# A change to a kernel

A Trainium2 kernel in Tile. Each change is traced through the code before it is run; then its result is given, and at the end why.

## The inputs

From the reference program:

~~~python
D_MODEL = 1024
BATCH = 1
SEQ = 512
DEPTH = 1
CONV_A_CH = 512
CONV_A_WIDTH = 31
CONV_A_LN_EPS = 1e-5
RWKV_HEADS = 8
RWKV_HEAD = 64
RWKV_DIM = RWKV_HEADS * RWKV_HEAD
LORA_W = 64
LORA_A = 64
LORA_G = 128
RWKV_GN_EPS = 64e-5
LRU_DIM = 1024
LRU_HEADS = 8
LRU_BLOCK = LRU_DIM // LRU_HEADS
LRU_CONV = 4
LRU_C = 8.0
N_EXPERTS = 64
TOP_K = 8
N_GROUPS = 8
TOPK_GROUPS = 4
EXPERT_FF = 256
SHARED_FF = 256
ROUTED_SCALE = 2.5
MOE_BLOCK = 128
NORM_EPS = 1e-6
N_BRANCH = 3
N_MOD = 6
COLS_A = 2 * CONV_A_CH
COLS_B = 3 * RWKV_DIM + LORA_W + LORA_A + LORA_G
COLS_C = 2 * LRU_DIM
COLS_G = N_BRANCH * D_MODEL
IN_COLS = COLS_A + COLS_B + COLS_C + COLS_G
MIX_SPLITS = (COLS_A, COLS_A + COLS_B, COLS_A + COLS_B + COLS_C)
RWKV_SPLITS = (RWKV_DIM, 2 * RWKV_DIM, 3 * RWKV_DIM, 3 * RWKV_DIM + LORA_W,
               3 * RWKV_DIM + LORA_W + LORA_A)
kernel_name = 'adaln_hybrid_conv_rwkv7_rglru_moe'
~~~

The reference program's inputs, by name, type and shape:

~~~text
x: float32 [1, 512, 1024]
c: float32 [1, 1024]
ada_w: float32 [1, 1024, 6144]
ada_b: float32 [1, 6144]
norm1: float32 [1, 1024]
norm2: float32 [1, 1024]
w_in: float32 [1, 1024, 7936]
conv_a_w: float32 [1, 31, 512]
conv_a_b: float32 [1, 512]
ln_a_g: float32 [1, 512]
ln_a_b: float32 [1, 512]
proj_a: float32 [1, 512, 1024]
mu_b: float32 [1, 1792]
w0: float32 [1, 512]
w_up: float32 [1, 64, 512]
a0: float32 [1, 512]
a_up: float32 [1, 64, 512]
g_up: float32 [1, 128, 512]
k_k: float32 [1, 512]
k_a: float32 [1, 512]
r_k: float32 [1, 8, 64]
gn_b_g: float32 [1, 512]
gn_b_b: float32 [1, 512]
proj_b: float32 [1, 512, 1024]
conv_c_w: float32 [1, 4, 1024]
conv_c_b: float32 [1, 1024]
lru_wa: float32 [1, 8, 128, 128]
lru_ba: float32 [1, 1024]
lru_wx: float32 [1, 8, 128, 128]
lru_bx: float32 [1, 1024]
lru_lambda: float32 [1, 1024]
proj_c: float32 [1, 1024, 1024]
w_out: float32 [1, 1024, 1024]
router_w: float32 [1, 1024, 64]
router_bias: float32 [1, 64]
exp_w1: float32 [1, 64, 1024, 256]
exp_w3: float32 [1, 64, 1024, 256]
exp_w2: float32 [1, 64, 256, 1024]
sh_w1: float32 [1, 1024, 256]
sh_w3: float32 [1, 1024, 256]
sh_w2: float32 [1, 256, 1024]
final_norm: float32 [1024]
~~~

## The kernel

This version passes the check below. Parts that the changes do not touch are left out, as marked.

~~~python
import math
from contextlib import ExitStack
import concourse.bass as bass
import concourse.tile as tile
from concourse import mybir
from concourse.bass import ds
from concourse._compat import with_exitstack
F32 = mybir.dt.float32
F32R = mybir.dt.float32r
BF = mybir.dt.bfloat16
I32 = mybir.dt.int32
AF = mybir.ActivationFunctionType
OP = mybir.AluOpType
AX = mybir.AxisListType
PSUM = bass.MemoryType.PSUM
DRAM = bass.MemoryType.DRAM
IOA = bass.IndirectOffsetOnAxis
P = 128
D = 1024
S = 512
KT = D // P
TT = S // P
CH = 64
NCH = S // CH
E = 64
RW0, CV0, LR0, GT0 = 1024, 0, 2816, 4864
DEC = math.exp(-0.5)
NORM_EPS = 1e-6
@with_exitstack
def trunk(ctx, tc, x, c, ada_w, ada_b, norm1, norm2, w_in, conv_a_w, conv_a_b, ln_a_g, ln_a_b,
# ... lines 31 to 35 left out
    V, A, G, T = nc.vector, nc.scalar, nc.gpsimd, nc.tensor
# ... lines 37 to 39 left out
    keep = ctx.enter_context(tc.tile_pool(name="keep", bufs=1))
    dram = ctx.enter_context(tc.tile_pool(name="dram", bufs=1, space=DRAM))
    def split(hi, lo, src, lo_engine=None):
        A.activation(hi, src, AF.Copy)
        (lo_engine or V).tensor_tensor(lo, src, hi.bitcast(F32), op=OP.subtract)
    def mm3(ps, l, r, first, last):
        T.matmul(ps, l[0], r[0], start=first, stop=False)
        T.matmul(ps, l[1], r[0], start=False, stop=False)
        T.matmul(ps, l[0], r[1], start=False, stop=last)
    iota = keep.tile([P, P], F32, name="iota")
    G.iota(iota, pattern=[[1, P]], base=0, channel_multiplier=0, allow_small_or_imprecise_dtypes=True)
    iop = keep.tile([P, 1], F32, name="iop")
    G.iota(iop, pattern=[[0, 1]], base=0, channel_multiplier=1, allow_small_or_imprecise_dtypes=True)
    ident = keep.tile([P, P], F32, name="ident")
    V.tensor_scalar(ident, iota, iop, None, op0=OP.is_equal)
    ones = keep.tile([P, P], F32, name="ones")
    V.memset(ones, 1.0)
    mhalf = keep.tile([P, 1], F32, name="mhalf")
    V.memset(mhalf, -0.5)
    def rsq(t):
        return G.tensor_tensor(t, t, mhalf.to_broadcast(list(t.shape)), op=OP.pow)
    def rsqw(t):
        A.activation(t, t, AF.Sqrt)
        V.reciprocal(t, t)
    modr = dram.tile([4, D], F32, name="modr")
    h2d = dram.tile([S, D], F32, name="h2d")
    acc, acc2 = (dram.tile([S, D], F32, name=n) for n in ("acc", "acc2"))
    table = dram.tile([P * 4 * E, 2], F32, name="table")
    rawst = ctx.enter_context(ExitStack())
    rawp = rawst.enter_context(tc.tile_pool(name="rawp", bufs=1))
    mix = ctx.enter_context(ExitStack())
    wp = mix.enter_context(tc.tile_pool(name="wp", bufs=1))
    zst = ExitStack()
    psi_close = ExitStack()
    psi = psi_close.enter_context(tc.tile_pool(name="psi", bufs=1, space=PSUM))
    big = zst.enter_context(tc.tile_pool(name="big", bufs=1))
    par, off = big.tile([P, 3, P], F32, name="par"), {}
    hT = (big.tile([P, KT, S], F32R, name="hT_hi"), big.tile([P, KT, S], F32R, name="hT_lo"))
# ... lines 78 to 82 left out
    at = 0
# ... lines 84 to 89 left out
    def col(name, i=0):
        o = off[name] + i
        return par[:, o // P, o % P:o % P + 1]
    def cols(name, n):
        o = off[name]
        return par[:, o // P, o % P:o % P + n]
    wi = w_in.rearrange("(k p) n -> p k n", p=P)
    def load_w(parts, pool=None, bufs=2, hi_on=None):
        raw = rawp.tile([P, KT, 256], F32, name="w_raw", bufs=2)
# ... lines 99 to 104 left out
        for h in range(2):
            hi = (pool or wp).tile([P, KT, P], F32R, name="w_hi", bufs=bufs)
            lo = (pool or wp).tile([P, KT, P], F32R, name="w_lo", bufs=bufs)
# ... lines 108 to 115 left out
    PSI = 2
    def in_tile(w):
        ps = psi.tile([P, S], F32, name="ps_in", bufs=PSI)
        for k in range(KT):
            mm3(ps, (w[0][:, k], w[1][:, k]), (hT[0][:, k], hT[1][:, k]), k == 0, k == KT - 1)
        return ps
    def in_cols(col0, hi_on=None):
        w = load_w([wi[:, :, col0:col0 + 256]], hi_on=hi_on)
        return in_tile(w[0]), in_tile(w[1])
    def pair(pool, n, name):
        return pool.tile([P, n, S], F32R, name=name + "_hi"), pool.tile([P, n, S], F32R, name=name + "_lo")
    psf_close = ExitStack()
    psf = psf_close.enter_context(tc.tile_pool(name="psf", bufs=1, space=PSUM))
    st0 = ExitStack()
    sp = st0.enter_context(tc.tile_pool(name="start", bufs=1))
    ps0 = st0.enter_context(tc.tile_pool(name="ps0", bufs=1, space=PSUM))
    cond = keep.tile([P, KT], F32, name="cond")
    A.dma_start(cond, c.rearrange("o (p k) -> p (o k)", p=P))
    A.activation(cond, cond, AF.Silu)
    xt = sp.tile([P, TT, D], F32, name="xt")
    for t in range(TT):
        nc.sync.dma_start(xt[:, t], x[t * P:(t + 1) * P])
    prow = sp.tile([P, 3, P], F32, name="prow")
    V.memset(prow, 0.0)
    def load_params(lo, hi, queue):
        for name, ap, n in plist[lo:hi]:
            o = off[name]
            queue.dma_start(prow[o % P:o % P + n, o // P], ap.rearrange("l (r q) -> (l r) q", q=P))
# ... lines 144 to 147 left out
    for i in range(4):
        a = sp.tile([P, KT, 2, 256], F32, name="ada", bufs=3)
# ... lines 150 to 156 left out
    first = [(w, (psf if i > 1 else psi).tile([P, S], F32, name="ps_in", bufs=2)) for i, w in enumerate(first)]
    pp, pm = ps0.tile([P, 3, P], F32, name="pp"), ps0.tile([P, 4, 2, 2], F32, name="pm")
    def params(i):
        T.transpose(pp[:, i], prow[:, i], ident)
        V.tensor_copy(par[:, i], pp[:, i])
    params(0)
    ss = sp.tile([P, TT], F32, name="ss")
    xnT = sp.tile([P, KT, S], F32, name="xnT")
# ... lines 165 to 174 left out
    for k in range(KT):
        pt = ps0.tile([P, S], F32, name="pt", bufs=2)
# ... lines 177 to 179 left out
    md = sp.tile([P, 4, 2, 2], F32, name="md")
# ... lines 181 to 183 left out
    def modulate(i):
        nonlocal last_acc
        acc1 = sp.tile([P, 2, 256], F32, name="acc1", bufs=2)
# ... lines 187 to 196 left out
    def project(i):
        for j in range(2):
            k = 2 * i + j
            hf = sp.tile([P, S], F32, name="hf", bufs=2)
            A.activation(hf, xnT[:, k], AF.Identity, bias=md[:, i, 0, j:j + 1], scale=md[:, i, 1, j:j + 1])
            with tc.issue_after(last_acc.ins):
                split(hT[0][:, k], hT[1][:, k], hf)
        for w, ps in first:
            for k in (2 * i, 2 * i + 1):
                mm3(ps, (w[0][:, k], w[1][:, k]), (hT[0][:, k], hT[1][:, k]), k == 0, k == KT - 1)
# ... lines 207 to 213 left out
    omu = big.tile([P, 14], F32, name="omu")
    V.tensor_scalar(omu, cols("mu", 14), -1.0, 1.0, op0=OP.mult, op1=OP.add)
    def shifted(ps, i, name, pool, bufs=1):
        t = pool.tile([P, S], F32, name=name, bufs=bufs)
        A.activation(t, ps, AF.Copy, scale=omu[:, i:i + 1])
        V.scalar_tensor_tensor(t[:, 1:], ps[:, :S - 1], col("mu", i), t[:, 1:], op0=OP.mult, op1=OP.add)
        return t
    pl = [ps for _, ps in first]
    xwa = shifted(pl[0], 12, "xwa", big)
    xg = shifted(pl[1], 13, "xg", big)
    A.activation(xwa[:CH], xwa[:CH], AF.Tanh)
    A.activation(xg, xg, AF.Tanh, scale=0.5)
    V.tensor_scalar(xg, xg, 0.5, 0.5, op0=OP.mult, op1=OP.add)
    st0.close()
    zd = dram.tile([16, P, S], F32, name="zd")
    gd = dram.tile([24, P, S], F32, name="gd")
    rst = ExitStack()
    rp = rst.enter_context(tc.tile_pool(name="rp", bufs=1))
    cst = ExitStack()
    lp = cst.enter_context(tc.tile_pool(name="lp", bufs=1))
    cp = lp
    tcol = iota[:, :CH]
    srow = rp.tile([P, 1], F32, name="srow")
    V.tensor_scalar(srow, iop, 63.5, -64.0, op0=OP.is_gt, op1=OP.mult)
    V.tensor_tensor(srow, srow, iop, op=OP.add)
    mask = rp.tile([P, 2, CH], F32, name="mask")
    V.tensor_scalar(mask[:, 0], tcol, srow, None, op0=OP.is_gt)
    V.tensor_scalar(mask[:, 1], tcol, srow, None, op0=OP.is_ge)
    lev = rp.tile([P, 6, CH], BF, name="lev")
    lw = rp.tile([P, 8, CH], I32, name="lw", tag="br", bufs=2)
    li, si, l2, s2 = (lw[:, i] for i in range(4))
    la = rp.tile([P, CH], BF, name="la")
# ... lines 246 to 248 left out
        V.tensor_scalar(l2, li, m, None, op0=OP.logical_shift_right)
        V.tensor_scalar(s2, si, m, None, op0=OP.logical_shift_right)
        V.tensor_tensor(lev[:, m], l2, s2, op=OP.is_gt)
        V.tensor_scalar(l2, l2, 1, None, op0=OP.logical_shift_right)
        V.tensor_scalar(s2, s2, 1, None, op0=OP.logical_shift_right)
        V.tensor_tensor(la, l2, s2, op=OP.is_equal)
        V.tensor_tensor(lev[:, m], lev[:, m], la, op=OP.mult)
    bones = rp.tile([P, P], F32, name="bones")
# ... lines 257 to 259 left out
    cmean = rp.tile([P, P], F32, name="cmean")
    V.scalar_tensor_tensor(cmean, bones, -1.0 / CH, ident, op0=OP.mult, op1=OP.add)
    smask = rp.tile([P, S // 2], BF, name="smask")
    V.memset(smask, 1.0)
    V.memset(smask.rearrange("p (c t) -> p c t", t=CH)[:, :, 0:1], 0.0)
    lora = rp.tile([P, 2, 512], F32, name="lora")
# ... lines 266 to 268 left out
    hcol = rp.tile([P, 16], F32, name="hcol")
# ... lines 270 to 272 left out
    hsel, hmean = rp.tile([P, 2], F32, name="hsel"), rp.tile([P, 2], F32, name="hmean")
# ... lines 274 to 281 left out
    psr = rst.enter_context(tc.tile_pool(name="psr", bufs=1, space=PSUM))
    psl = rst.enter_context(tc.tile_pool(name="psl", bufs=1, space=PSUM))
    def rkv(j):
        for nm, base, i0 in (("k", 512, 4), ("r", 0, 0), ("v", 1024, 8)):
            if (nm, 2 * j) in kr:
                continue
            p2 = in_cols(RW0 + base + j * 256)
            for h in range(2):
                kr[nm, 2 * j + h] = shifted(p2[h], i0 + 2 * j + h, nm, rp, 4)
    UC = 4
    US = UC * CH
    HQ = (slice(0, CH), slice(CH, P))
    identc = rp.tile([P, CH], F32, name="identc")
    V.tensor_tensor(identc, ident[:, :CH], ident[:, CH:], op=OP.add)
    state = {}
    def chunked(t):
        return t.rearrange("p (c t) -> p c t", c=UC)
    def over(t, n=UC):
        return t[:, None].to_broadcast([t.shape[0], n, *t.shape[1:]])
    def bank(n=512):
        return psl.tile([P, 512], F32, name="ps_u", bufs=2)[:, :n]
    class Heads:
        def __init__(s, n=CH, base=None, at=0):
            s.t, s.at, s.n = base.t if base else psr.tile([P, 2, 512], F32, name="ps_r", bufs=2), at, n
        def view(s, h, i=None):
            if i is None:
                return s.t[HQ[h], h, s.at:s.at + UC * s.n].rearrange("p (c t) -> p c t", c=UC)
            return s.t[HQ[h], h, s.at + i * s.n:s.at + (i + 1) * s.n]
        def mm(s, *lr, one=None):
            for i in range(UC) if one is None else (one,):
                for h, q in enumerate(HQ):
                    for j, (l, r) in enumerate(lr):
                        l_, r_ = (a[q, i] if one is None else a[q] for a in (l, r))
                        T.matmul(s.view(h, i), l_, r_, start=j == 0, stop=j == len(lr) - 1)
            return s
        def turn(s, src):
            for i in range(UC):
                for h, q in enumerate(HQ):
                    T.matmul(s.view(h, i), src[q, i], identc[q], start=True, stop=True)
            return s
        def out(s, fn):
            for h, q in enumerate(HQ):
                fn(q, s.view(h))
    def head_power(sq, sel, v, op, power):
# ... lines 326 to 328 left out
        h4 = rp.tile([P, 2, 2], F32, name="h4", bufs=2)
        V.tensor_scalar(h4, ps, v, None, op0=op)
        power(h4)
        hb = rp.tile([P, 2, P], F32, name="hb")
# ... lines 333 to 337 left out
    def unit(c, hf):
# ... lines 339 to 342 left out
        ew = rp.tile([P, 6, US], F32, name="ew", bufs=2)
# ... lines 344 to 350 left out
        V.tensor_scalar(sg, sg, 0.5, 0.5, op0=OP.mult, op1=OP.add)
        V.tensor_tensor_scan(L, smask, sg, 0.0, op0=OP.mult, op1=OP.add)
        V.tensor_tensor(sg, L, sg, op=OP.subtract)
        A.activation(eL, L, AF.Exp, scale=-DEC)
        A.activation(sg, sg, AF.Exp, scale=-DEC)
        A.activation(eN, L, AF.Exp, scale=DEC)
        dc = rp.tile([P, UC], F32, name="dc", bufs=2)
        V.tensor_copy(dc, chunked(eL)[:, :, CH - 1])
        yield
        A.activation(sq, k, AF.Square, scale=kkc)
        inverse = head_power(sq, hsel, 1e-24, OP.max, lambda t: V.reciprocal(t, t))
        yield
        zq = rp.tile([P, UC, 2, CH], F32, name="zq", bufs=2)
        V.scalar_tensor_tensor(zq[:, :, 0], chunked(k), kkc, chunked(sg), op0=OP.mult, op1=OP.mult)
        V.tensor_tensor(zq[:, :, 1], chunked(r), chunked(eL), op=OP.mult)
        A.activation(kp, a, AF.Identity, scale=hcol[:, 8 + c:9 + c], bias=hcol[:, 12 + c:13 + c])
        V.tensor_tensor(kp, kp, k, op=OP.mult)
        V.scalar_tensor_tensor(b, a, 1.0, inverse, op0=OP.add, op1=OP.mult)
        V.scalar_tensor_tensor(sq, k, kkc, eN, op0=OP.mult, op1=OP.mult)
        V.scalar_tensor_tensor(b, b, 0.5, sq, op0=OP.mult, op1=OP.mult)
        yield
        V.tensor_tensor(eN, kp, eN, op=OP.mult)
        bc, kc = chunked(b), chunked(eN)
        zt = rp.tile([P, UC, 3, CH], F32, name="zt", bufs=2)
        bt = rp.tile([P, UC, 4, CH], F32, name="bt", bufs=2)
        at = rp.tile([P, UC, 2, CH], F32, name="at", bufs=2)
# ... lines 377 to 395 left out
        T.matmul(ps, bones, sq, start=True, stop=True)
        bon = rp.tile([P, US], F32, name="bon", bufs=2)
        V.tensor_tensor(bon, ps, v, op=OP.mult)
        A.activation(bon, bon, AF.Identity, bias=col("gn_b", c))
        yield
        inv = rp.tile([P, 2, UC, CH], F32, name="inv", bufs=2)
        Tt, Ti = inv[:, 0], inv[:, 1]
        V.tensor_tensor(Tt, bt[:, :, 0], over(lev[:, 0]), op=OP.mult)
        V.tensor_tensor(Tt, over(identc), Tt, op=OP.subtract)
        Heads().turn(Tt).out(lambda q, p: A.activation(Ti[q], p, AF.Copy))
        yield
        for m in range(1, 6):
            Bm = rp.tile([P, UC, CH], F32, name="Bm", bufs=4)
# ... lines 409 to 411 left out
            Y = rp.tile([P, UC, CH], F32, name="Y", bufs=2)
# ... lines 413 to 424 left out
        X, X2 = rp.tile([P, UC, P], F32, name="X", bufs=2), wide(zt[:, :, :2])
# ... lines 426 to 429 left out
        wu = rp.tile([P, UC, P], F32, name="wu", bufs=2)
        Heads(P).mm((Tt, X2)).out(lambda q, p: V.tensor_tensor(wu[q], p, X[q], op=OP.subtract))
        yield
        W, U = wu[:, :, :CH], wu[:, :, CH:]
        GT, mw = (rp.tile([P, UC, CH], F32, name=n, bufs=2) for n in ("GT", "mw"))
# ... lines 435 to 438 left out
        ny = rp.tile([P, 2, UC, CH], F32, name="ny", bufs=2)
# ... lines 440 to 444 left out
        y = rp.tile([P, US], F32, name="y", bufs=2)
        nd = rp.tile([P, UC, CH], F32, name="nd", bufs=2)
        V.tensor_tensor(nd, ny[:, 0], dc[:, :, None].to_broadcast([P, UC, CH]), op=OP.mult)
        for i in range(UC):
# ... lines 449 to 457 left out
            if more:
                p1.mm((mw[:, i], st), one=0)
                sn = rp.tile([P, CH], F32, name="state", bufs=4)
                ns = rp.tile([P, CH], F32, name="ns", bufs=2)
# ... lines 462 to 468 left out
        gn = rp.tile([P, 2, US], F32, name="gn", bufs=2)
        d, sq = gn[:, 0], gn[:, 1]
        ps = bank(US)
        T.matmul(ps, cmean, y, start=True, stop=True)
# ... lines 473 to 479 left out
        V.tensor_tensor(d, d, ps, op=OP.mult)
        nc.sync.dma_start(zd[4 + c, :, tq], d)
    def abreast(*units):
        left = list(units)
        while left:
            left = [g for g in left if next(g, left) is not left]
    def gates(i):
        j, b = divmod(i, 3)
        for h, ps in enumerate(in_cols(GT0 + b * D + j * 256)):
            sg = wp.tile([P, S], F32, name="sg", bufs=2)
            A.activation(sg, ps, AF.Tanh, scale=0.5)
            nc.sync.dma_start(gd[b * 8 + 2 * j + h], sg)
    LATE = 6
    rkv(0)
    abreast(unit(0, 0), unit(1, 0))
    om = cp.tile([P, P], F32, name="om")
    V.memset(om, 1.0 / 512)
    u = cp.tile([P, 4, S], F32, name="u")
    V.tensor_scalar(cols("caw", 124), cols("caw", 124), 0.5, None, op0=OP.mult)
    lnh = cp.tile([P, 8], F32, name="lnh")
    V.tensor_scalar(lnh[:, :4], cols("lng", 4), 0.5, None, op0=OP.mult)
    V.tensor_scalar(lnh[:, 4:], cols("lnb", 4), 0.5, None, op0=OP.mult)
    ut = [cp.tile([P, 30 + S], F32, name=f"ut{i}") for i in range(4)]
# ... lines 503 to 509 left out
    def taps(ct):
        A.activation(u[:, ct], ut[ct][:, :S], AF.Identity, scale=col("caw", ct), bias=col("cab", ct))
        for w in range(1, 31):
            V.scalar_tensor_tensor(u[:, ct], ut[ct][:, w:w + S], col("caw", w * 4 + ct), u[:, ct],
                                   op0=OP.mult, op1=OP.add)
# ... lines 515 to 520 left out
    pmn = psi.tile([P, S], F32, name="ps_in", bufs=PSI)
# ... lines 522 to 527 left out
    pvr = psi.tile([P, S], F32, name="ps_in", bufs=PSI)
    for ct in range(4):
        T.matmul(pvr, om, ut[ct][:, :S], start=(ct == 0), stop=(ct == 3))
    prs = cp.tile([P, S], F32, name="prs")
# ... lines 532 to 541 left out
    lp = rst.enter_context(tc.tile_pool(name="lp2", bufs=1))
    sc = [lp.tile([P, 8], F32, name=f"sc{i}") for i in range(6)]
    lam = cols("lam", 8)
    V.tensor_scalar(sc[0], lam, -1.0, None, op0=OP.mult)
    V.tensor_tensor(sc[1], lam, sc[0], op=OP.min)
    A.activation(sc[1], sc[1], AF.Exp)
    V.tensor_scalar(sc[2], sc[1], 1.0, None, op0=OP.add)
    V.tensor_scalar(sc[3], sc[2], -1.0, None, op0=OP.add)
    A.activation(sc[2], sc[2], AF.Ln)
    V.tensor_scalar(sc[4], sc[3], 0.0, None, op0=OP.is_equal)
    V.tensor_tensor(sc[5], sc[3], sc[4], op=OP.add)
    V.tensor_tensor(sc[2], sc[2], sc[4], op=OP.add)
    V.reciprocal(sc[5], sc[5])
    V.tensor_tensor(sc[2], sc[2], sc[5], op=OP.mult)
    V.tensor_tensor(sc[1], sc[1], sc[2], op=OP.mult)
    V.tensor_scalar(sc[0], sc[0], 0.0, None, op0=OP.max)
    V.tensor_tensor(sc[0], sc[0], sc[1], op=OP.add)
    c4 = lp.tile([P, 8], F32, name="c4")
    V.tensor_scalar(c4, sc[0], -4.0, None, op0=OP.mult)
    lbh = lp.tile([P, 16], F32, name="lbh")
    V.tensor_scalar(lbh[:, :8], cols("lba", 8), 0.5, None, op0=OP.mult)
    V.tensor_scalar(lbh[:, 8:], cols("lbx", 8), 0.5, None, op0=OP.mult)
    def lru(j):
        yg, xp, xc, ga, gx = ([lp.tile([P, S + 3 * (n == "xp")], F32, name=f"{n}{h}") for h in range(2)]
# ... lines 566 to 581 left out
        for h in range(2):
            i = 2 * j + h
            wl = lp.tile([P, 2, P], F32, name="wl", bufs=2)
            nc.sync.dma_start(wl[:, 0], lru_wa[0, i])
            nc.sync.dma_start(wl[:, 1], lru_wx[0, i])
            for z, dst in ((0, ga[h]), (1, gx[h])):
                ps = psi.tile([P, S], F32, name="ps_in", bufs=PSI)
# ... lines 589 to 613 left out
    mtp = ctx.enter_context(tc.tile_pool(name="mTp", bufs=1, side="right"))
    mT = [[mtp.tile([P, 2, KT, P], F32R, name=f"{n}{i}") for i in range(2)] for n in ("mT_hi", "mT_lo")]
    mst = ExitStack()
    zz = pair(mst.enter_context(tc.tile_pool(name="zzp", bufs=1, side="right")), 16, "z")
    def modulation(half, pool, psum):
        ps = psum.tile([P, 512], F32, name="ps_a")
        for k in range(KT):
            for g2 in range(2):
                raw = pool.tile([P, 2, 512], F32, name="adar", bufs=2)
# ... lines 623 to 628 left out
        br = pool.tile([P, 512], F32, name="br")
        for g in range(4):
            q, at = slice(32 * g, 32 * g + 1), (1 + half) * 2 * D + g * 512
            nc.scalar.dma_start(br[q], ada_b[:, at:at + 512])
            if not half and g > 1:
                bp = pool.tile([P, KT, CH], F32, name="bp")[q]
# ... lines 635 to 638 left out
            if half and g < 2:
                nr = pool.tile([P, 512], F32, name="nr", tag="m", bufs=2)[q]
# ... lines 641 to 644 left out
    lp = lst.enter_context(tc.tile_pool(name="lp3", bufs=1))
    psa = lst.enter_context(tc.tile_pool(name="psa", bufs=1, space=PSUM))
    mod = modulation(0, lp, psa)
    for i in range(16):
        zr = lp.tile([P, S], F32, name="zr", bufs=4)
# ... lines 650 to 659 left out
    mp = mp_st.enter_context(tc.tile_pool(name="mp", bufs=1))
    psm = mp_st.enter_context(tc.tile_pool(name="psm", bufs=1, space=PSUM))
    pav, pbv, pcv = (a.rearrange("(k p) n -> p k n", p=P) for a in (proj_a, proj_b, proj_c))
    mod = modulation(1, mp, psm)
    for j in range(4):
# ... lines 665 to 667 left out
        sgs = mp.tile([P, 3, 2, S], F32, name="sgs", bufs=2)
# ... lines 669 to 672 left out
        for h in range(2):
            m = mp.tile([P, S], F32, name="m", bufs=2)
            for b, (w, k0, n, z0) in enumerate(((wab, 0, 4, 0), (wab, 4, 4, 4), (wc, 0, 8, 8))):
                ps = psm.tile([P, S], F32, name="ps_p", bufs=4)
# ... lines 677 to 687 left out
    z0 = mp.tile([P, 4 * E, 2], F32, name="z0")
# ... lines 689 to 693 left out
    tb = mp.tile([P, 4 * E, 2], F32, name="tb")
# ... lines 695 to 702 left out
    NL = 96
# ... lines 704 to 706 left out
    ew1 = est.enter_context(tc.tile_pool(name="ew1", bufs=1, side="right"))
    hst = ExitStack()
    hp = hst.enter_context(tc.tile_pool(name="hp", bufs=1))
    psh = hst.enter_context(tc.tile_pool(name="psh", bufs=1, space=PSUM))
    ost = ExitStack()
    op_ = ost.enter_context(tc.tile_pool(name="op", bufs=1, side="right"))
    pso = ost.enter_context(tc.tile_pool(name="pso", bufs=1, space=PSUM, side="right"))
    wo = [op_.tile([P, KT, D], F32R, name=n) for n in ("wo_hi", "wo_lo")]
    for k in range(0, KT, 2):
        wr = rawp.tile([P, 2, D], F32, name="wr", tag="w_raw", bufs=2)
# ... lines 717 to 719 left out
    g1, sh2, sc2 = (hp.tile([P, D], F32, name=n) for n in ("g1", "sh2", "sc2"))
    for i, t in enumerate((g1, sh2, sc2)):
        nc.scalar.dma_start(t, modr[i:i + 1].to_broadcast([P, D]))
    rw = hp.tile([P, KT, E], F32, name="rw")
    nc.scalar.dma_start(rw, router_w[0].rearrange("(p k) e -> p k e", k=KT))
    rbias = hp.tile([P, E], F32, name="rbias")
    nc.scalar.dma_start(rbias, router_bias.to_broadcast([P, E]))
    first = keep.tile([1, 2], I32, name="first")
    row, ti = hp.tile([P, TT, 8, 2], F32, name="row"), hp.tile([P, TT, 8], I32, name="ti")
    for t in range(TT):
        G.tensor_scalar(row[:, t, :, 0].bitcast(I32), iop.to_broadcast([P, 8]), 128.0 * t, None, op0=OP.add)
    def rt(shape, name, dt=F32, bufs=1, tag=None):
        return hp.tile([P] + shape, dt, name=name, bufs=2 if tag in ("x1", "h2", "tm", "hf2") else bufs, tag=tag or name)
# ... lines 733 to 736 left out
    before, ones_b = rt([P], "before", BF), rt([P], "ones_b", BF)
    V.tensor_scalar(before, iota, iop, None, op0=OP.is_gt)
# ... lines 739 to 742 left out
    def first_two():
        cp = psh.tile([P, E], F32, name="ps_m", bufs=2)
# ... lines 745 to 765 left out
        V.tensor_tensor(gt, other, own, op=OP.is_gt)
        V.tensor_tensor(eq, other, own, op=OP.is_equal)
        V.tensor_tensor(eq, eq, low, op=OP.mult)
        V.tensor_tensor(gt, gt, eq, op=OP.add)
        V.tensor_reduce(rk, gt, axis=AX.X, op=OP.add)
# ... lines 771 to 775 left out
        V.match_replace(out=rep, in_to_replace=t8, in_values=bf, imm_value=-3e38)
        V.tensor_scalar(M, rep, -3e38, None, op0=OP.is_equal)
        return s, M, V.tensor_copy(Mb[:, t], M)
    def place(t, s, M):
        pos = psh.tile([P, E], F32, name="ps_m", bufs=2)
# ... lines 781 to 784 left out
        V.scalar_tensor_tensor(sel, s, 1.0, M, op0=OP.mult, op1=OP.mult, accum_out=sm)
        V.reciprocal(sm, sm)
        V.tensor_scalar(W, sel, sm, 2.5, op0=OP.mult, op1=OP.mult)
        blk, key, d8, jk = rt([E], "blk", tag="biased"), rt([E], "key"), rt([8], "d8"), rt([E], "jk")
        V.tensor_scalar(blk, pos, 127.5, None, op0=OP.is_gt)
        for v in (255.5, 383.5):
            V.scalar_tensor_tensor(blk, pos, v, blk, op0=OP.is_gt, op1=OP.add)
        V.scalar_tensor_tensor(key, pos, 256.0, ecol, op0=OP.mult, op1=OP.add)
        V.scalar_tensor_tensor(key, blk, -32767.0, key, op0=OP.mult, op1=OP.add)
        V.tensor_tensor(key, key, M, op=OP.mult)
# ... lines 795 to 799 left out
    def fill(t):
        for j in range(8):
            st = G.indirect_dma_start(out=table, out_offset=IOA(ap=ti[:, t, j:j + 1], axis=0), in_=row[:, t, j],
                                      in_offset=None)
            if filled:
                tc.declare_no_dep(st.ins, group="table", reason="rows of the table are distinct")
            tc.add_to_no_dep_group("table", st.ins)
            filled.append(st.ins)
    def after_fill(read):
        for w in filled:
            tc.add_manual_dep(read.ins, w.name, mybir.DependencyInfo(mybir.DependencyClass.Sync, mybir.DependencyReason.DATA),
                              reason="the whole table is read")
    shw = [ew1.tile([P, 1024], F32, name=f"shw{u}", tag=f"wl{u}") for u in range(6)]
    h2F = [ew1.tile([P, KT, P], F32, name=f"h2F{t}", tag=f"wh{t}") for t in range(TT)]
# ... lines 814 to 819 left out
    ss2 = hp.tile([P, TT, 2], F32, name="ss2")
    halves = [slice(j * 512, j * 512 + 512) for j in range(2)]
    po, root, sM = {}, {}, {}
    for ts in ((0, 1), (2,), (3,)):
        for t in ts:
            for j in range(2):
                po[t, j] = pso.tile([P, 512], F32, name="ps_o", bufs=4)
# ... lines 827 to 830 left out
        for t in ts:
            tq = slice(t * P, t * P + P)
            x1 = hp.tile([P, D], F32, name="x1", bufs=2)
            nc.sync.dma_start(x1, x[tq])
            h2 = hp.tile([P, D], F32, name="h2", bufs=2)
            for j, q in enumerate(halves):
                tm = hp.tile([P, 512], F32, name="tm", bufs=2)
# ... lines 838 to 848 left out
            plg = psh.tile([P, E], F32, name="plg", tag="ps_m", bufs=2)
            for g2, q in enumerate(halves):
                V.scalar_tensor_tensor(h2[:, q], h2[:, q], rs, sh2[:, q], op0=OP.mult, op1=OP.add)
                ps = psh.tile([P, 4, P], F32, name="ps_t")
# ... lines 853 to 875 left out
    ew = est.enter_context(tc.tile_pool(name="ew", bufs=1, side="right"))
    pse = est.enter_context(tc.tile_pool(name="pse", bufs=1, space=PSUM, side="right"))
    ra, rad = [ew.tile([P, 4096], F32, name=f"ra{s}") for s in range(2)], [ew.tile([P, 2048], F32, name=f"rad{s}") for s in range(2)]
    w1v, w3v = (a[0].rearrange("e (p k) f -> p e (k f)", k=KT) for a in (exp_w1, exp_w3))
    w2v = exp_w2[0].rearrange("e (k p) f -> p e k f", p=P)
    def sync_after(i, first):
        if first is not None:
            tc.add_manual_dep(i.ins, first.ins.name, mybir.DependencyInfo(mybir.DependencyClass.Sync, mybir.DependencyReason.DATA),
                              reason="other transfers go first")
    def load_up(raw, row, j, after=None):
        e = nc.sync.value_load(first[0:1, j:j + 1] if row is None else items[0:1, row, j:j + 1], min_val=0, max_val=E - 1)
        up = raw[j % 2]
        i = nc.sync.dma_start(up[:, :2048], w1v[:, ds(e, 1)].rearrange("p e f -> p (e f)"))
        sync_after(i, after)
        nc.sync.dma_start(up[:, 2048:], w3v[:, ds(e, 1)].rearrange("p e f -> p (e f)"))
    def load_down(raw, row, j):
        e = nc.sync.value_load(first[0:1, j:j + 1] if row is None else items[0:1, row, j:j + 1], min_val=0, max_val=E - 1)
        nc.sync.dma_start(raw.rearrange("p (k f) -> p k f", k=2), w2v[:, ds(e, 1)].rearrange("p e k f -> p (e k) f"))
    load_up(ra, None, 0)
    load_down(rad[0], None, 0)
    cps = psh.tile([P, E], F32, name="ps_m", bufs=2)
    for t in range(TT):
# ... lines 898 to 900 left out
    load_up(ra, None, 1, sM[3][2])
    sv = rt([2, E], "sv")
    V.scalar_tensor_tensor(sv[:, 0], cps, 256.0, nf, op0=OP.min, op1=OP.mult)
    V.tensor_scalar(sv[:, 1], cps, -256.0, 0.0, op0=OP.add, op1=OP.max)
    svf = sv.rearrange("p a e -> p (a e)")
    cls, cum = rt([3, P], "cls", tag="x1"), rt([2, P], "cum", tag="x1")
    V.tensor_scalar(cls[:, 0], svf, 128.5, None, op0=OP.is_gt)
    V.tensor_scalar(cls[:, 2], svf, 0.5, None, op0=OP.is_gt)
    V.scalar_tensor_tensor(cls[:, 1], svf, 64.5, cls[:, 2], op0=OP.is_lt, op1=OP.mult)
    for j in range(2):
        V.tensor_tensor_scan(cum[:, j], ones, cls[:, j], (2.0, 0.0)[j], op0=OP.mult, op1=OP.add)
    nn_, mi = rt([2], "nn_"), rt([3], "mi", I32)
    V.scalar_tensor_tensor(mi[:, 0:1], cum[:, 0, P - 1:], 31.0, cum[:, 1, P - 1:], op0=OP.min, op1=OP.min)
    V.tensor_scalar(mi[:, 1:2], mi[:, 0:1], 1, None, op0=OP.logical_shift_right)
    V.tensor_scalar(nn_[:, 0:1], mi[:, 1:2], 2.0, None, op0=OP.mult)
    V.tensor_scalar(nn_[:, 1:2], nn_[:, 0:1], 0.5, 2.0, op0=OP.is_lt, op1=OP.mult)
    V.scalar_tensor_tensor(hf_, cps, 128.5, hf_, op0=OP.is_gt, op1=OP.mult)
    lf, L, cl_ = rt([2, P], "lf", tag="h2"), rt([2, P], "left", tag="x1"), rt([2 * P], "cl_", tag="h2")
    for j in range(2):
        V.scalar_tensor_tensor(lf[:, j], cum[:, j], nn_[:, 0:1], cls[:, j], op0=OP.is_le, op1=OP.mult)
    V.tensor_tensor(cls[:, 2], cls[:, 2], lf[:, 1], op=OP.subtract)
    V.tensor_tensor(L[:, 1], cls[:, 0], lf[:, 0], op=OP.subtract)
    V.scalar_tensor_tensor(L[:, 1, :E], hf_, nn_[:, 1:2], L[:, 1, :E], op0=OP.mult, op1=OP.add)
    V.tensor_tensor(L[:, 0], cls[:, 2], lf[:, 0], op=OP.subtract)
    V.tensor_tensor_scan(cl_, ones[:, 0:1].to_broadcast([P, 2 * P]), L.rearrange("p a e -> p (a e)"), nn_[:, 1:2], op0=OP.mult, op1=OP.add)
    V.tensor_copy(mi[:, 2:3], cl_[:, 2 * P - 1:])
    it, jk2, th = rt([5], "it"), rt([2 * P], "jk2", tag="tm"), rt([1], "th")
    V.scalar_tensor_tensor(jk2[:, :P], cum[:, 0], iop, ones, op0=OP.is_le, op1=OP.mult, accum_out=it[:, 0:1])
    V.scalar_tensor_tensor(jk2[:, :P], cum[:, 1], iop, ones, op0=OP.is_le, op1=OP.mult, accum_out=it[:, 1:2])
    one2 = ones[:, 0:1].to_broadcast([P, 2 * P])
    V.scalar_tensor_tensor(jk2, cl_, iop, one2, op0=OP.is_le, op1=OP.mult, accum_out=it[:, 2:3])
    V.tensor_tensor(th, iop, nn_[:, 0:1], op=OP.subtract)
    for j in range(2):
        if j:
            V.tensor_scalar(th, th, 2.0, None, op0=OP.add)
        V.scalar_tensor_tensor(jk2, cl_, th, one2, op0=OP.is_le, op1=OP.mult, accum_out=it[:, 3 + j:4 + j])
    V.tensor_scalar(th, th, 1.5, None, op0=OP.is_gt)
    V.tensor_tensor(it[:, 3:5], it[:, 3:5], it[:, 0:2], op=OP.subtract)
    V.scalar_tensor_tensor(it[:, 0:2], it[:, 3:5], th, it[:, 0:2], op0=OP.mult, op1=OP.add)
    V.tensor_tensor(it[:, 0:1], it[:, 0:1], fep, op=OP.add)
    V.scalar_tensor_tensor(th, nn_[:, 1:2], 0.5, fep, op0=OP.mult, op1=OP.mult)
    V.tensor_tensor(it[:, 2:3], it[:, 2:3], th, op=OP.add)
    v_, c_, b_, r_ = (rt([3], n) for n in ("v_", "c_", "b_", "r_"))
    V.tensor_scalar(v_, it[:, 0:3], 255.0, None, op0=OP.min)
    V.tensor_scalar(b_, v_, 127.5, None, op0=OP.is_gt)
    V.scalar_tensor_tensor(v_, b_, -128.0, v_, op0=OP.mult, op1=OP.add)
    V.tensor_scalar(r_, v_, 63.5, None, op0=OP.is_gt)
    V.scalar_tensor_tensor(v_, r_, -64.0, v_, op0=OP.mult, op1=OP.add)
    V.scalar_tensor_tensor(b_, r_, 2.0, b_, op0=OP.mult, op1=OP.add)
    V.scalar_tensor_tensor(c_, v_, 4.0, b_, op0=OP.mult, op1=OP.add)
    items = ew.tile([1, 7, P], I32, name="items")
    iv = items[:, 0:6].rearrange("o (b a) e -> o a b e", a=2)
    V.memset(items[:, 6], 0)
    for a, src in enumerate((v_, c_)):
        ips = psh.tile([1, 3, P], F32, name="it_ps", tag="ps_m", bufs=2)
# ... lines 956 to 958 left out
    V.tensor_copy(items[:, 6, 0:2], mi[0:1, 1:3])
    hst.close()
    rawst.close()
    n_four = nc.values_load(items[0:1, 6, 0:1], min_val=0, max_val=15)
    n_left = nc.values_load(items[0:1, 6, 1:2], min_val=0, max_val=NL)
    ep = est.enter_context(tc.tile_pool(name="ep", bufs=1))
    psx = est.enter_context(tc.tile_pool(name="psx", bufs=1, space=PSUM))
    xg = [ep.tile([P, D], F32, name=f"xg{b}") for b in range(2)]
    xc = ep.tile([P, 512], F32, name="xc")
    for t in [*xg, xc]:
        V.memset(t, 0.0)
    idxw = ep.tile([P, 4 * E + 1, 2], I32, name="idxw")
    V.memset(idxw[:, 4 * E], S)
    after_fill(nc.sync.dma_start(idxw[:, :4 * E].bitcast(F32).rearrange("p a x -> p (a x)"),
                                 table.rearrange("(p c) x -> p (c x)", p=P)))
    idc = ep.tile([P, 4 * E, 2], I32, name="idc")
# ... lines 975 to 977 left out
    up = ep.tile([P, 1], F32, name="up")
    V.tensor_scalar(up, iop, 63.5, None, op0=OP.is_gt)
    G.tensor_scalar(idc[:, :, 0], idc[:, :, 0], 2.0, up, op0=OP.mult, op1=OP.add)
    rc, rcd = [ep.tile([P, 4096], F32, name=f"rc{s}") for s in range(2)], ep.tile([P, 2048], F32, name="rcd")
    ia = [ep.tile([P, 2, 2], I32, name=f"ia{s}") for s in range(2)]
    ic = [ep.tile([P, 2], I32, name=f"ic{s}") for s in range(2)]
    h2c, accc = (t.rearrange("t (a d) -> (t a) d", a=2) for t in (h2d, acc2))
    GA, GC, GL = 0, 2, 4
    def gather_a(row, j, n=2):
        s = j % 2
        cl = G.value_load(items[0:1, row + 1, j:j + 1], min_val=0, max_val=4 * E - 1)
        G.tensor_copy(ia[s], idxw[:, ds(cl, 2)])
        for b in range(n):
            G.indirect_dma_start(out=xg[b], out_offset=None, in_=h2d, in_offset=IOA(ap=ia[s][:, b, 0:1], axis=0),
                                 bounds_check=S - 1, oob_is_err=False)
    def gather_c(row, j):
        s = j % 2
        cl = G.value_load(items[0:1, row + 1, j:j + 1], min_val=0, max_val=4 * E - 1)
        copied = G.tensor_copy(ic[s], idc[:, ds(cl, 1)].rearrange("p c x -> p (c x)"))
        G.indirect_dma_start(out=xc, out_offset=None, in_=h2c, in_offset=IOA(ap=ic[s][:, 0:1], axis=0),
                             bounds_check=2 * S - 1, oob_is_err=False)
        return copied
    def slots(src, shape, name):
        t = ep.tile([P] + shape, I32, name=name, bufs=2)
        V.tensor_copy(t, src)
        return t
    def split_a(j, u, up=None):
        if u < 4:
            src = (up or ra[j % 2]).rearrange("p (z k f) -> p k z f", z=2, k=KT)[:, 2 * u:2 * u + 2]
            split(*(w[u].rearrange("p (k z f) -> p k z f", k=2, z=2) for w in (wh, wl)), src)
        else:
            split(wh[u], wl[u], rad[j % 2][:, (u - 4) * 1024:(u - 3) * 1024])
    def x_a(b, g):
        pt = psx.tile([P, 4, P], F32, name="pt", bufs=2)
        for k in range(4):
            T.transpose(pt[:, k], xg[b][:, (g * 4 + k) * P:(g * 4 + k + 1) * P], ident)
        split(h2T[0][b][:, g * 4:g * 4 + 4], h2T[1][b][:, g * 4:g * 4 + 4], pt)
    def up_a(ph, u):
        for k in (2 * u, 2 * u + 1):
            q = slice(k % 2 * 512, k % 2 * 512 + 512)
            for b in ph:
                T.matmul(ph[b], h2T[0][b][:, k], wh[u][:, q], start=(k == 0), stop=False)
                T.matmul(ph[b], h2T[0][b][:, k], wl[u][:, q], start=False, stop=False)
                T.matmul(ph[b], h2T[1][b][:, k], wh[u][:, q], start=False, stop=(k == KT - 1))
    def ps_up(bs):
        return {b: pse.tile([P, 512], F32, name="ph", bufs=2) for b in bs}
    def act_a(ph, w=None):
        hw = ew.tile([P, 256], F32, name="hw", bufs=2)
        A.activation(hw, ph[:, :256], AF.Silu)
        V.scalar_tensor_tensor(hw, hw, 1.0 if w is None else w.bitcast(F32), ph[:, 256:], op0=OP.mult, op1=OP.mult)
        return hw
    def turn_a(hws):
        n = len(hws)
        p3 = pse.tile([P, 2, 2, P], F32, name="p3")
        for b in range(n):
            for k in range(2):
                T.transpose(p3[:, b, k], hws[b][:, k * P:(k + 1) * P], ident)
        hh, hl = ew.tile([P, 2, 2, P], F32R, name="hh"), ew.tile([P, 2, 2, P], F32R, name="hl")
        split(hh[:, :n], hl[:, :n], p3[:, :n])
        return [(hh[:, b], hl[:, b]) for b in range(n)]
    def down_a(hT, gate, y=None):
        if y is None:
            y = ew.tile([P, D], F32, name="y", bufs=2)
        for h in range(2):
            py = pse.tile([P, 512], F32, name="py", bufs=2)
# ... lines 1043 to 1049 left out
        return y
    def add_a(y, at, beside=None, to=acc):
        st = G.indirect_dma_start(out=to, out_offset=IOA(ap=at, axis=0), in_=y, in_offset=None,
                                  compute_op=OP.add, bounds_check=S - 1, oob_is_err=False)
        g = beside or f"run {st.ins.name}"
        if beside:
            tc.declare_no_dep(st.ins, group=g, reason="the rows of a run are distinct")
        tc.add_to_no_dep_group(g, st.ins)
        return g
    def x_c(j):
        pt = psx.tile([P, 4, P], F32, name="pt", bufs=2)
        for k in range(4):
            T.transpose(pt[:, k], xc[:, k * P:(k + 1) * P], ident)
        xt_ = ep.tile([P, 4, P], F32, name="xct")
        A.activation(xt_, pt, AF.Copy)
        return xt_
    def up_c(j, xt_):
        ph = psx.tile([P, 512], F32, name="phc")
        for k in range(KT):
            l = xt_[:, k % 4, k // 4 * CH:k // 4 * CH + CH]
            for z in range(2):
                T.matmul(ph[z * CH:z * CH + CH, :256], l, rc[j % 2][:, z * 2048 + k * 256:z * 2048 + k * 256 + 256],
                         start=(k == 0), stop=(k == KT - 1))
        return ph
    def act_c(ph):
        hw = ep.tile([P, 256], F32, name="hwc")
        A.activation(hw[CH:], ph[:CH, :256], AF.Silu)
        V.tensor_tensor(hw[CH:], hw[CH:], ph[CH:, :256], op=OP.mult)
        return hw
    def turn_c(hw):
        pt = psx.tile([P, 4, P], F32, name="pt", bufs=2)
        for k in range(2):
            T.transpose(pt[:, k, :CH], hw[CH:, k * P:(k + 1) * P], ident[CH:, CH:])
        hc = ep.tile([P, 2, CH], F32, name="hc")
        V.tensor_copy(hc, pt[:, :2, :CH])
        return hc
    def down_c(j, sl, hc):
        py = pse.tile([P, 512], F32, name="py", bufs=2)
        for k in range(2):
            for z in range(2):
                q = 4096 + k * 1024 + z * 512
                T.matmul(py[z * CH:z * CH + CH], hc[:, k], rcd[:, q - 4096:q - 3584], start=(k == 0), stop=(k == 1))
        y = ep.tile([P, 512], F32, name="yc")
        V.scalar_tensor_tensor(y, py, sl[:, 1:2].bitcast(F32), gm2c, op0=OP.mult, op1=OP.mult)
        G.indirect_dma_start(out=accc, out_offset=IOA(ap=sl[:, 0:1], axis=0), in_=y, in_offset=None,
                             compute_op=OP.add, bounds_check=2 * S - 1, oob_is_err=False)
    def pair_of_runs(j):
# ... lines 1097 to 1101 left out
        sa, sc_ = slots(ia[j % 2], [2, 2], "sa"), slots(ic[j % 2], [2], "sc_")
# ... lines 1103 to 1105 left out
        for u in range(4):
            up_a(ph, u)
            if u < 3:
                split_a(j + 1, u)
        hw = [act_a(ph[b], sa[:, b, 1:2]) for b in range(2)]
        x_a(0, 0)
        x_a(0, 1)
        phc = up_c(j, xt_)
        split_a(j + 1, 3)
        hT = turn_a(hw)
        hwc = act_c(phc)
        x_a(1, 0)
        x_a(1, 1)
        run = add_a(down_a(hT[0], gm2), sa[:, 0, 0:1])
        gather_a(GA, j + 2)
        hc = turn_c(hwc)
        add_a(down_a(hT[1], gm2), sa[:, 1, 0:1], run)
        split_a(j + 1, 4)
        split_a(j + 1, 5)
        down_c(j, sc_, hc)
    def turn_b(hw):
        p3 = pse.tile([P, 2, 2, P], F32, name="p3")
        for k in range(2):
            T.transpose(p3[:, 0, k], hw[:, k * P:(k + 1) * P], ident)
        hb = ew.tile([P, 2, P], F32, name="hb", tag="hh")
        A.activation(hb, p3[:, 0], AF.Copy)
        return hb
    def down_b(i, hb):
        y = ew.tile([P, D], F32, name="y", bufs=2)
        for h in range(2):
            py, q = pse.tile([P, 512], F32, name="py", bufs=2), slice(h * 512, h * 512 + 512)
            for k in range(2):
                T.matmul(py, hb[:, k], rad[i % 2][:, k * 1024 + h * 512:k * 1024 + h * 512 + 512], start=(k == 0), stop=(k == 1))
            V.tensor_tensor(y[:, q], py, gm2[:, q], op=OP.mult)
        return y
    def block(i):
        if i:
            load_up(ra, GL, i + 2)
        up = rc[0] if i == 1 else None
        ph = ps_up((0,))
        for u in range(4):
            up_a(ph, u)
            if u < 3:
                split_a(i + 1, u, up)
        hw = act_a(ph[0], ia[i % 2][:, 0, 1:2])
        sa = slots(ia[i % 2], [2, 2], "sa")
        split_a(i + 1, 3, up)
        x_a(0, 0)
        x_a(0, 1)
        hT = turn_b(hw)
        gather_a(GL, i + 2, 1)
        add_a(down_b(i, hT), sa[:, 0, 0:1], to=acc2)
        load_down(rad[i % 2], GL, i + 2)
    gs, tok = rad[1][:, :D], ew.tile([P, TT], I32, name="tok")
# ... lines 1160 to 1163 left out
    for t in range(TT):
        ph = ps_up((t,))[t]
        for k in range(KT):
            T.matmul(ph, h2F[t][:, k], shw[k // 2][:, k % 2 * 512:k % 2 * 512 + 512], start=(k == 0), stop=(k == KT - 1))
        hw = act_a(ph)
        p3 = pse.tile([P, 2, 2, P], F32, name="p3")
        for k in range(2):
            T.transpose(p3[:, 0, k], hw[:, k * P:(k + 1) * P], ident)
        hb = ew.tile([P, 2, P], F32, name="hb", tag="hh")
        A.activation(hb, p3[:, 0], AF.Copy)
        y = rc[1][:, t % 2 * D:t % 2 * D + D] if t > 1 else ew.tile([P, D], F32, name="y", bufs=2)
        for h in range(2):
            py, q = pse.tile([P, 512], F32, name="py", bufs=2), slice(h * 512, h * 512 + 512)
            for k in range(2):
                T.matmul(py, hb[:, k], shw[4 + k][:, q], start=(k == 0), stop=(k == 1))
            V.tensor_tensor(y[:, q], py, gs[:, q], op=OP.mult)
        ysh.append(y)
    wh = [ew1.tile([P, 1024], F32R, name=f"wh{u}") for u in range(6)]
    wl = [ew1.tile([P, 1024], F32R, name=f"wl{u}") for u in range(6)]
    rows = [mtp.tile([P, 2, D], F32, name=f"rows{i}", tag=f"mT_{n}1") for i, n in enumerate(("hi", "lo"))]
    gm2, fn, gm2c = rows[0][:, 0], rows[0][:, 1], rows[1][:, 0, :512]
    with tc.manual_schedule():
# ... lines 1186 to 1194 left out
        nc.sync.dma_start(fn[0:1], final_norm[None, :])
        A.activation(gm2, gs, AF.Copy)
        for z in range(2):
            zq = slice(z * CH, z * CH + CH)
            A.activation(gm2c[zq], gs[zq, z * 512:z * 512 + 512], AF.Copy)
        for t in range(2, TT):
            run = add_a(ysh[t], tok[:, t:t + 1], run)
        for u in range(6):
            split_a(0, u)
        load_down(rad[1], GA, 1)
        with ExitStack() as nest:
            for i in range(15):
                nest.enter_context(tc.If(n_four > i))
                pair_of_runs(2 * i)
                pair_of_runs(2 * i + 1)
        nc.scalar.dma_start(rc[1].rearrange("p (t d) -> p t d", t=TT), acc.rearrange("(t p) d -> p t d", p=P))
        for h in range(2):
            py, q = pse.tile([P, 512], F32, name="py", bufs=2), slice(h * 512, h * 512 + 512)
            T.matmul(py, ones[0:1], fn[0:1, q], start=True, stop=True)
            A.activation(fn[:, q], py, AF.Copy)
        with ExitStack() as nest:
            for i in range(NL):
                nest.enter_context(tc.If(n_left > i))
                block(i)
    fs = ew.tile([P, TT], F32, name="fs")
    for t in range(TT):
        m, q = rc[0][:, t * D:t * D + D], rc[1][:, t * D:t * D + D]
        (nc.sync, nc.scalar)[t % 2].dma_start(m, acc2[t * P:(t + 1) * P])
        V.tensor_tensor(m, m, q, op=OP.add)
        A.activation(q, m, AF.Square, scale=1.0 / 32, accum_out=fs[:, t:t + 1])
        rs = fs[:, t:t + 1]
        V.tensor_scalar(rs, rs, NORM_EPS, None, op0=OP.add)
        rsq(rs)
        V.scalar_tensor_tensor(m, m, rs, fn, op0=OP.mult, op1=OP.mult)
        (nc.sync, nc.scalar)[t % 2].dma_start(out[t * P:(t + 1) * P], m)
    est.close()
_INS = ['x', 'c', 'ada_w', 'ada_b', 'norm1', 'norm2', 'w_in', 'conv_a_w', 'conv_a_b', 'ln_a_g', 'ln_a_b', 'proj_a',
# ... lines 1232 to 1234 left out
_OUTS = [((1, 512, 1024), 'float32')]
def kernel(**inputs):
# ... lines 1237 to 1240 left out
    from concourse.bass_utils import run_bass_kernel_spmd as _run
    nc = _bacc.Bacc("TRN2", target_bir_lowering=False, num_devices=1)
    arrays, args = {}, []
    for name in _INS:
        a = _np.ascontiguousarray(inputs[name])
        arrays[f"in_{name}_dram"] = a
        args.append(nc.dram_tensor(f"in_{name}_dram", a.shape, _mybir.dt.from_np(a.dtype), kind="ExternalInput").ap())
    for i, (shape, dtype) in enumerate(_OUTS):
        dt = _mybir.dt.from_np(_np.dtype(dtype))
        args.append(nc.dram_tensor(f"out_{i}_dram", shape, dt, kind="ExternalOutput").ap())
# ... lines 1251 to 1255 left out
~~~

## The check

Each version is built for the chip and then run in the instruction-level simulator with its race detector on. The run must end, and the outputs must be finite and agree with the reference within bounds. A version can fail by a data race, a semaphore race, a deadlock, NaN or inf, wrong values, a read of memory that it has not written, or a refusal by the build. The simulator fills memory that was never written with NaN and refuses most reads of bytes that still belong to an earlier tile. Tile gives a tile its slot at its first write; tiles of one tag take their slots in the order in which the code first writes them, while other ready work may be reordered; a deadlock over slots is found when the kernel is built.

## Change 1, to the kernel above

~~~diff
--- before.py
+++ after.py
@@ -909,7 +909,7 @@
     V.scalar_tensor_tensor(cls[:, 1], svf, 64.5, cls[:, 2], op0=OP.is_lt, op1=OP.mult)
     for j in range(2):
         V.tensor_tensor_scan(cum[:, j], ones, cls[:, j], (2.0, 0.0)[j], op0=OP.mult, op1=OP.add)
-    nn_, mi = rt([2], "nn_"), rt([3], "mi", I32)
+    nn_, mi = rt([2], "nn_"), rt([6], "mi", I32)
     V.scalar_tensor_tensor(mi[:, 0:1], cum[:, 0, P - 1:], 31.0, cum[:, 1, P - 1:], op0=OP.min, op1=OP.min)
     V.tensor_scalar(mi[:, 1:2], mi[:, 0:1], 1, None, op0=OP.logical_shift_right)
     V.tensor_scalar(nn_[:, 0:1], mi[:, 1:2], 2.0, None, op0=OP.mult)
@@ -924,6 +924,9 @@
     V.tensor_tensor(L[:, 0], cls[:, 2], lf[:, 0], op=OP.subtract)
     V.tensor_tensor_scan(cl_, ones[:, 0:1].to_broadcast([P, 2 * P]), L.rearrange("p a e -> p (a e)"), nn_[:, 1:2], op0=OP.mult, op1=OP.add)
     V.tensor_copy(mi[:, 2:3], cl_[:, 2 * P - 1:])
+    V.tensor_scalar(mi[:, 5:6], mi[:, 2:3], 1, None, op0=OP.logical_shift_right)
+    V.scalar_tensor_tensor(mi[:, 3:4], mi[:, 5:6], -2.0, cl_[:, 2 * P - 1:], op0=OP.mult, op1=OP.add)
+    V.scalar_tensor_tensor(mi[:, 4:5], cl_[:, 2 * P - 1:], 0.5, mi[:, 3:4], op0=OP.is_gt, op1=OP.subtract)
     it, jk2, th = rt([5], "it"), rt([2 * P], "jk2", tag="tm"), rt([1], "th")
     V.scalar_tensor_tensor(jk2[:, :P], cum[:, 0], iop, ones, op0=OP.is_le, op1=OP.mult, accum_out=it[:, 0:1])
     V.scalar_tensor_tensor(jk2[:, :P], cum[:, 1], iop, ones, op0=OP.is_le, op1=OP.mult, accum_out=it[:, 1:2])
@@ -956,11 +959,12 @@
         for j in range(3):
             T.matmul(ips[:, j], src[:, j:j + 1], ident, start=True, stop=True)
         V.tensor_copy(iv[:, a], ips)
-    V.tensor_copy(items[:, 6, 0:2], mi[0:1, 1:3])
+    V.tensor_copy(items[:, 6, 0:4], mi[0:1, 1:5])
     hst.close()
     rawst.close()
     n_four = nc.values_load(items[0:1, 6, 0:1], min_val=0, max_val=15)
     n_left = nc.values_load(items[0:1, 6, 1:2], min_val=0, max_val=NL)
+    last_even, last_odd = (nc.values_load(items[0:1, 6, i:i + 1], min_val=0, max_val=1) for i in (2, 3))
     ep = est.enter_context(tc.tile_pool(name="ep", bufs=1))
     psx = est.enter_context(tc.tile_pool(name="psx", bufs=1, space=PSUM))
     xg = [ep.tile([P, D], F32, name=f"xg{b}") for b in range(2)]
@@ -990,6 +994,12 @@
         for b in range(n):
             G.indirect_dma_start(out=xg[b], out_offset=None, in_=h2d, in_offset=IOA(ap=ia[s][:, b, 0:1], axis=0),
                                  bounds_check=S - 1, oob_is_err=False)
+    def gather_rows(row, j):
+        s = j % 2
+        cl = G.value_load(items[0:1, row + 1, j:j + 1], min_val=0, max_val=4 * E - 1)
+        G.tensor_copy(ia[s], idxw[:, ds(cl, 2)])
+        return lambda: G.indirect_dma_start(out=xg[0], out_offset=None, in_=h2d, in_offset=IOA(ap=ia[s][:, 0, 0:1], axis=0),
+                                            bounds_check=S - 1, oob_is_err=False)
     def gather_c(row, j):
         s = j % 2
         cl = G.value_load(items[0:1, row + 1, j:j + 1], min_val=0, max_val=4 * E - 1)
@@ -1127,10 +1137,8 @@
         p3 = pse.tile([P, 2, 2, P], F32, name="p3")
         for k in range(2):
             T.transpose(p3[:, 0, k], hw[:, k * P:(k + 1) * P], ident)
-        hb = ew.tile([P, 2, P], F32, name="hb", tag="hh")
         A.activation(hb, p3[:, 0], AF.Copy)
-        return hb
-    def down_b(i, hb):
+    def down_b(i):
         y = ew.tile([P, D], F32, name="y", bufs=2)
         for h in range(2):
             py, q = pse.tile([P, 512], F32, name="py", bufs=2), slice(h * 512, h * 512 + 512)
@@ -1148,14 +1156,17 @@
             if u < 3:
                 split_a(i + 1, u, up)
         hw = act_a(ph[0], ia[i % 2][:, 0, 1:2])
-        sa = slots(ia[i % 2], [2, 2], "sa")
+        V.tensor_copy(sb[i % 2], ia[i % 2])
         split_a(i + 1, 3, up)
+        gather = gather_rows(GL, i + 2)
+        if i:
+            add_a(down_b(i - 1), sb[(i - 1) % 2][:, 0, 0:1], to=acc2)
+            load_down(rad[(i - 1) % 2], GL, i + 1)
+        turn_b(hw)
         x_a(0, 0)
         x_a(0, 1)
-        hT = turn_b(hw)
-        gather_a(GL, i + 2, 1)
-        add_a(down_b(i, hT), sa[:, 0, 0:1], to=acc2)
-        load_down(rad[i % 2], GL, i + 2)
+        gather()
+    hb, sb = xc.rearrange("p (a k s) -> p a k s", a=2, k=2)[:, 0], [ep.tile([P, 2, 2], I32, name=f"sb{i}") for i in range(2)]
     gs, tok = rad[1][:, :D], ew.tile([P, TT], I32, name="tok")
     nc.sync.dma_start(gs, modr[3:4].to_broadcast([P, D]))
     for t in range(TT):
@@ -1216,6 +1227,9 @@
             for i in range(NL):
                 nest.enter_context(tc.If(n_left > i))
                 block(i)
+        for z, last in enumerate((last_even, last_odd)):
+            with tc.If(last > 0):
+                add_a(down_b(z), sb[z][:, 0, 0:1], to=acc2)
     fs = ew.tile([P, TT], F32, name="fs")
     for t in range(TT):
         m, q = rc[0][:, t * D:t * D + D], rc[1][:, t * D:t * D + D]
~~~

### Trace

1. The diff, hunk by hunk.
 - `mi` grows from 3 to 6 int32 columns (pool `hp`).
 - Three Vector instructions write `mi[:, 5:6]`, `mi[:, 3:4]`, `mi[:, 4:5]`.
 - `items[:, 6, 0:4]` is copied from `mi[0:1, 1:5]`, and `last_even`, `last_odd` are loaded.
 - `gather_rows` copies `ia[s]` and returns a closure that issues the gather into `xg[0]`.
 - `turn_b` no longer makes `hb`; it writes a name `hb` of the enclosing function. `down_b(i)` no longer takes `hb` as a parameter.
 - `block(i)` copies `ia` to `sb[i % 2]`, performs the down projection of item i-1, loads `rad[(i-1) % 2]`, then turns `hw` and transposes the next rows.
 - A line before `gs, tok` binds `hb` to a view of `xc`, and `sb` to two `ep` tiles of [P, 2, 2] int32.
 - A tail of two `If` blocks finishes the last item.

2. Parity values. With n = `cl_[:, 2P-1]`, column 5 is n >> 1, column 3 is n - 2(n >> 1), and column 4 is (n > 0.5) minus column 3. For n = 0 the two flags are 0, 0. For n = 1 they are 1, 0, and the last index 0 is even. For n = 2 they are 0, 1, and the last index is 1. For n = 95 they are 1, 0, and the last index is 94. All values are small, so the fp32 arithmetic is exact. Column 5 is written from column 2 after `V.tensor_copy(mi[:, 2:3], ...)`. The copy maps `mi[1..4]` onto `items[6, 0..3]`, which are n_four, n_left, even, odd. This matches the indices (2, 3) of the loads. The values lie in 0..1, as `max_val=1` demands.

3. Weights of the down projection. Does each item find its own data in `rad`? In the old code, block 0 used `rad[0]`, block 1 used `rad[1]`, and the reload in block i fetched item i+2.
 - New block 0: no down projection, no load.
 - Block 1: `down_b(0)` reads `rad[0]`, then `load_down(rad[0], GL, 2)`.
 - Block 2: `down_b(1)` reads `rad[1]`, then item 3 goes to `rad[1]`.
 - Block 94: `down_b(93)` reads `rad[1]`, then item 95 goes to `rad[1]`. The tail with `last_even` reads `rad[0]`, loaded in block 93 with item 94.
 The weights agree.

4. Row indices and scales. Does `gather_rows` overwrite `ia[i % 2]` too soon? It has s = (i+2) % 2 = i % 2. Both readers, `act_a(ph[0], ia[i % 2][:, 0, 1:2])` and `V.tensor_copy(sb[i % 2], ia[i % 2])`, are traced before the GpSimd copy, so the write waits for them. The scatter for item i-1 reads `sb[(i-1) % 2]`, which is next rewritten in block i+1. The gather into `xg[0]` is issued by `gather()` after `x_a(0, 0)` and `x_a(0, 1)`, which read the old rows. Those close by the recorded accesses. The scatter between the copy and the gather touches only `y`, `sb` and `acc2`.

5. The turned activations. In block i, `down_b(i - 1)` must read `hb` before `turn_b(hw)` writes it, and the code has that order. One buffer suffices by program order. The tail reads the final contents. The intended view is legal: `xc` has 512 = 2 * 2 * 128 columns, and `[:, 0]` gives [P, 2, P].

6. Which object does the name `hb` denote when `turn_b` and `down_b` run? Both functions have no local `hb` now, so they look it up in `trunk` at call time. The new line binds it to the view of `xc`, but directly below, in the same scope, stands the shared-expert loop `for t in range(TT):` with
 `hb = ew.tile([P, 2, P], F32, name="hb", tag="hh")`.
 That line is unchanged and executes for t = 0, 1, 2, 3. A Python `for` opens no scope, so after t = 3 `hb` is the fourth tile of tag `hh`, not the view of `xc`. Every `block(i)` is called later, under `tc.manual_schedule()`. No printed line binds `hb` back in `trunk`; the binding inside `head_power` is local to that function.

7. What shares the tag? `turn_a` makes `hh = ew.tile([P, 2, 2, P], F32R, name="hh")` in the pool `ew`, with `bufs=1` from the pool. The explicit `tag="hh"` on `hb` places it in that same one slot. `hb` of t = 3 takes the slot with its first write, `A.activation(hb, p3[:, 0], AF.Copy)`. In the old code its last reader was the fourth shared matmul, so the slot was free before `pair_of_runs(0)`.

8. Order now. After t = 3 the traced sequence is:
 - `pair_of_runs(0)` inside `tc.If(n_four > 0)`, which calls `turn_a(hw)` and first writes a new `hh`;
 - more pairs, up to `pair_of_runs(29)`;
 - `block(0)`, whose `turn_b` writes the old `hb`;
 - `block(1)`, whose `down_b(0)` reads it; and so on to the tail.
 All 30 pairs and 96 blocks are traced at build time whatever the run-time counts. The old `hb` is released only after all its accessors, the last being the matmuls of the tail `down_b(1)`. The new `hh` needs that release before its first write. The blocks follow the pairs in the traced order, and both lie in `If` units whose contents do not mix with the outside. So `hh` in pair 0 waits for the release of `hb`, which waits for blocks behind pair 0: a cycle over the single slot. Part of `pair_of_runs` is left out, but its call `hT = turn_a(hw)` is printed.

9. Could the scheduler escape by moving the blocks ahead? They share `acc2`, `ph`, `h2T`, `ra` and `wh` with the pairs, and the region is manually ordered. The blocks depend on `xg` and weights that the pairs write. No escape is visible.

10. Remaining places. `sb` is not rebound and is written in block i before its reader in block i+1. `xc` is simply unused by the blocks. The two `sb` tiles add 32 bytes of data plus padding, a small growth. Each tail scatter gets its own group and is ordered by `acc2`. None of these adds a fault.

11. Weighing. The pipelining arithmetic holds for weights, indices and parity. The fault is the late-bound name: the shared-expert loop replaces the view of `xc` by a tile of the one-slot tag `hh`, whose life then spans all later `hh` tiles of `turn_a`. It is met on every build, before any value is computed. A slot deadlock reported by the build is the forecast; a stale-tile refusal is the less likely form of the same fault.

Verdict before the run: it deadlocks (chance of passing: 4 in 100).

### Result

The version deadlocked.

~~~text
DeadlockException: Deadlock detected!
Tile hh_8467 (needed by I-8310, BassTileConditionalBlock from kernel.py::1216) is waiting for a slot of tag 'hh' (without tag= or offset=, a tile's tag is its name) of pool 'ew' (bufs=1); all of that tag's slots are held by hb_8152.
If the tiles on a line above must be live at the same time, raise bufs= for their tag or give some of them another tag.
  line 1265, in kernel: with _tile.TileContext(nc) as tc:
~~~

## Trying a fix

Steps 6 to 8 found it: `hb_8152` is the shared loop's last `hb`, kept live by the late lookup in `turn_b` and `down_b`; `hh_8467`, needed by I-8310, waits for the one 'hh' slot. The view must be bound after that loop.

~~~diff
--- before.py
+++ after.py
@@ -1167,5 +1167,4 @@
         x_a(0, 1)
         gather()
-    hb, sb = xc.rearrange("p (a k s) -> p a k s", a=2, k=2)[:, 0], [ep.tile([P, 2, 2], I32, name=f"sb{i}") for i in range(2)]
     gs, tok = rad[1][:, :D], ew.tile([P, TT], I32, name="tok")
     nc.sync.dma_start(gs, modr[3:4].to_broadcast([P, D]))
@@ -1190,4 +1189,5 @@
             V.tensor_tensor(y[:, q], py, gs[:, q], op=OP.mult)
         ysh.append(y)
+    hb, sb = xc.rearrange("p (a k s) -> p a k s", a=2, k=2)[:, 0], [ep.tile([P, 2, 2], I32, name=f"sb{i}") for i in range(2)]
     wh = [ew1.tile([P, 1024], F32R, name=f"wh{u}") for u in range(6)]
     wl = [ew1.tile([P, 1024], F32R, name=f"wl{u}") for u in range(6)]
~~~

The fourth shared `hb` again ends with its matmuls, so the one 'hh' slot is free before the pairs. Blocks then use 256 columns of `xc`, free of gathers once the pairs end. No tile is added by the repair. The remaining risk lies in what the deadlock hid: the two extra loaded values held to the tail, the small `sb` tiles, and the left-out prefetch lines. The traced parity, weights and row order agree, so a pass is likely. Chance of passing: 86 in 100.

The patched version passed the check.

The pass confirms that, with the view bound after the shared loop, the slot cycle is gone and no second fault that the check sees was behind it; the patched version was not run on a chip. The patch cures the fault and gives up no part of the change. The cause's "must be bound after that loop" is too strong: renaming the loop's variable would also do. `hb` is still bound in two places in `trunk`: in the shared-expert loop and at the view. No other printed line needs the same repair.

## Why change 1 failed

A nested Python function looks up a free name when it is called, so it sees the last binding made before the call; this is the language's rule. A tile keeps its slot until its last traced access, and the pool's `bufs=1` leaves one slot for the tag. Before the change, `turn_b` made its own `hb` and `down_b` received it as a parameter, so each tile's life ended within its block.

On a chip. The build stops while the instructions are being ordered, so no program exists and nothing reaches a chip.

The trace in hindsight. Step 6 decided it: it asked which object `hb` denotes at call time and found the shared-expert loop rebinding it. Steps 7 and 8 followed this to the single slot. The recount agrees: 15 trips of two calls give 30 pairs, `NL = 96` gives 96 blocks, and the tail calls `down_b(0)` and `down_b(1)`. Step 8 relied on the printed `hT = turn_a(hw)` in the partly left-out `pair_of_runs`. Step 9 guessed how far the scheduler may reorder under `tc.manual_schedule()`; the result settles that it found no escape. It also settles the doubt in step 11 between a slot deadlock and a stale-tile refusal. The pass of the patched version supports the parity, index and weight checks of steps 2 to 5, as far as the check's inputs reach them.

To carry over. When a change turns a function's parameter or local name into one looked up in the enclosing scope, search that whole scope for later bindings of the name before the call. If one binds a pool tile, check whether its lengthened life crosses later tiles of the same tag.
